# Second feed-forward block: high and low activation halves stored side by side, so one 512-column product per weight tile replaces two 256-column ones

A Trainium2 kernel in Tile, reviewed for correctness before it was run.

## The reference

~~~python
import math
import jax, jax.numpy as jnp
from jax import lax
import numpy as np
D_MODEL = 1024
BATCH = 1
SEQ = 256
DEPTH = 1
SSM_GROUP = 16
N_SSM_GROUPS = 32
SSM_WIDTH = SSM_GROUP * N_SSM_GROUPS
SSM_STATE = 64
DT_MIN = 0.001
DT_MAX = 0.1
N_HEADS = 8
HEAD_DIM = 64
ATTN_WIDTH = N_HEADS * HEAD_DIM
MOBA_BLOCK = 256
MOBA_TOPK = 3
Q_CHUNK = 128
ROPE_THETA = 10000.0
D_FF = 2816
RMS_EPS = 1e-6
NEG_INF = -1e30
IN_WIDTH = SSM_WIDTH + 3 * ATTN_WIDTH + 2 * D_MODEL
kernel_name = "hybrid_s5_moba_macaron_block"
def rmsnorm(x, gain):
    xf = x.astype(jnp.float32)
    inv = lax.rsqrt(jnp.mean(xf * xf, axis=-1, keepdims=True) + RMS_EPS)
    return (xf * inv).astype(x.dtype) * gain
def swiglu(h, w_gate, w_up, w_down):
    return (jax.nn.silu(h @ w_gate) * (h @ w_up)) @ w_down
def rotary(x):
    L = x.shape[1]
    pos = jnp.arange(L, dtype=jnp.float32)
    inv_freq = ROPE_THETA ** (-jnp.arange(0, HEAD_DIM, 2, dtype=jnp.float32) / HEAD_DIM)
    ang = pos[:, None] * inv_freq[None, :]
    cos = jnp.cos(ang)[None, :, None, :].astype(x.dtype)
    sin = jnp.sin(ang)[None, :, None, :].astype(x.dtype)
    x1, x2 = jnp.split(x, 2, axis=-1)
    return jnp.concatenate([x1 * cos - x2 * sin, x2 * cos + x1 * sin], axis=-1)
def _complex_linear_combine(e1, e2):
    a1r, a1i, b1r, b1i = e1
    a2r, a2i, b2r, b2i = e2
    ar = a2r * a1r - a2i * a1i
    ai = a2r * a1i + a2i * a1r
    br = a2r * b1r - a2i * b1i + b2r
    bi = a2r * b1i + a2i * b1r + b2i
    return (ar, ai, br, bi)
def s5_mixer(u, a_re, a_im, b_re, b_im, c_re, c_im, d, log_dt):
    Bsz, L, _ = u.shape
    ug = u.astype(jnp.float32).reshape(Bsz, L, N_SSM_GROUPS, SSM_GROUP)
    dt = jnp.exp(log_dt.astype(jnp.float32))[:, None]
    ar = a_re.astype(jnp.float32)
    ai = a_im.astype(jnp.float32)
    mag = jnp.exp(ar * dt)
    abar_r = mag * jnp.cos(ai * dt)
    abar_i = mag * jnp.sin(ai * dt)
    den = ar * ar + ai * ai
    nr = abar_r - 1.0
    ni = abar_i
    fr = ((nr * ar + ni * ai) / den)[..., None]
    fi = ((ni * ar - nr * ai) / den)[..., None]
    br = b_re.astype(jnp.float32)
    bi = b_im.astype(jnp.float32)
    bbar_r = fr * br - fi * bi
    bbar_i = fr * bi + fi * br
    bu_r = jnp.einsum('blgh,gph->blgp', ug, bbar_r)
    bu_i = jnp.einsum('blgh,gph->blgp', ug, bbar_i)
    a_r = jnp.broadcast_to(abar_r, bu_r.shape)
    a_i = jnp.broadcast_to(abar_i, bu_i.shape)
    _, _, xr, xi = lax.associative_scan(_complex_linear_combine, (a_r, a_i, bu_r, bu_i), axis=1)
    y = (jnp.einsum('blgp,ghp->blgh', xr, c_re.astype(jnp.float32))
         - jnp.einsum('blgp,ghp->blgh', xi, c_im.astype(jnp.float32))
         + d.astype(jnp.float32).reshape(N_SSM_GROUPS, SSM_GROUP) * ug)
    return y.reshape(Bsz, L, SSM_WIDTH).astype(u.dtype)
def moba_attention(q, k, v):
    Bsz, H, L, Dh = q.shape
    nb = -(-L // MOBA_BLOCK)
    pad = nb * MOBA_BLOCK - L
    kp = jnp.pad(k, ((0, 0), (0, 0), (0, pad), (0, 0)))
    vp = jnp.pad(v, ((0, 0), (0, 0), (0, pad), (0, 0)))
    kb = kp.reshape(Bsz, H, nb, MOBA_BLOCK, Dh)
    vb = vp.reshape(Bsz, H, nb, MOBA_BLOCK, Dh)
    kmean = jnp.mean(kb.astype(jnp.float32), axis=3)
    ksel = min(MOBA_TOPK, nb)
    scale = HEAD_DIM ** -0.5
    bi = jnp.arange(Bsz)[:, None, None, None]
    hi = jnp.arange(H)[None, :, None, None]
    blk_ids = jnp.arange(nb)
    def chunk(c):
        q0 = c * Q_CHUNK
        qc = lax.dynamic_slice_in_dim(q, q0, Q_CHUNK, axis=2)
        cur = q0 // MOBA_BLOCK
        gate = jnp.einsum('bhqd,bhnd->bhqn', qc.astype(jnp.float32), kmean)
        gate = jnp.where(blk_ids < cur, gate, NEG_INF)
        _, idx = lax.top_k(gate, ksel)
        valid = idx < cur
        kg = kb[bi, hi, idx]
        vg = vb[bi, hi, idx]
        s_sel = jnp.einsum('bhqd,bhqskd->bhqsk', qc, kg).astype(jnp.float32) * scale
        s_sel = jnp.where(valid[..., None], s_sel, NEG_INF).reshape(Bsz, H, Q_CHUNK, ksel * MOBA_BLOCK)
        k_own = lax.dynamic_slice_in_dim(kp, cur * MOBA_BLOCK, MOBA_BLOCK, axis=2)
        v_own = lax.dynamic_slice_in_dim(vp, cur * MOBA_BLOCK, MOBA_BLOCK, axis=2)
        s_own = jnp.einsum('bhqd,bhkd->bhqk', qc, k_own).astype(jnp.float32) * scale
        qpos = q0 + jnp.arange(Q_CHUNK)
        kpos = cur * MOBA_BLOCK + jnp.arange(MOBA_BLOCK)
        s_own = jnp.where(kpos[None, :] <= qpos[:, None], s_own, NEG_INF)
        p = jax.nn.softmax(jnp.concatenate([s_sel, s_own], axis=-1), axis=-1)
        p_sel = p[..., :ksel * MOBA_BLOCK].reshape(Bsz, H, Q_CHUNK, ksel, MOBA_BLOCK).astype(v.dtype)
        p_own = p[..., ksel * MOBA_BLOCK:].astype(v.dtype)
        return (jnp.einsum('bhqsk,bhqskd->bhqd', p_sel, vg)
                + jnp.einsum('bhqk,bhkd->bhqd', p_own, v_own))
    outs = lax.map(chunk, jnp.arange(L // Q_CHUNK))
    return outs.transpose(1, 0, 3, 2, 4).reshape(Bsz, L, H * Dh)
def hybrid_mixer(h, w_in, a_re, a_im, b_re, b_im, c_re, c_im, d, log_dt,
                 glu_w, glu_b, w_branch_ssm, w_branch_attn, w_out):
    Bsz, L, _ = h.shape
    proj = h @ w_in
    offs = np.cumsum([SSM_WIDTH, ATTN_WIDTH, ATTN_WIDTH, ATTN_WIDTH, D_MODEL]).tolist()
    u, q, k, v, g_ssm, g_attn = jnp.split(proj, offs, axis=-1)
    y_ssm = jax.nn.gelu(s5_mixer(u, a_re, a_im, b_re, b_im, c_re, c_im, d, log_dt))
    y_ssm = y_ssm * jax.nn.sigmoid(y_ssm @ glu_w + glu_b)
    branch_a = y_ssm @ w_branch_ssm
    q = rotary(q.reshape(Bsz, L, N_HEADS, HEAD_DIM)).transpose(0, 2, 1, 3)
    k = rotary(k.reshape(Bsz, L, N_HEADS, HEAD_DIM)).transpose(0, 2, 1, 3)
    v = v.reshape(Bsz, L, N_HEADS, HEAD_DIM).transpose(0, 2, 1, 3)
    branch_b = moba_attention(q, k, v) @ w_branch_attn
    merged = jax.nn.sigmoid(g_ssm) * branch_a + jax.nn.sigmoid(g_attn) * branch_b
    return merged @ w_out
def setup_inputs(seed: int = 0) -> dict:
    key = jax.random.key(seed)
    ks = iter(jax.random.split(key, 40))
    def nrm(shape, scale):
        return jax.random.normal(next(ks), shape, jnp.float32) * scale
    def gain(shape):
        return 1.0 + nrm(shape, 0.01)
    G, P, Hg = N_SSM_GROUPS, SSM_STATE, SSM_GROUP
    a_im_base = jnp.pi * jnp.arange(P, dtype=jnp.float32)
    return {
        "x": nrm((BATCH, SEQ, D_MODEL), 1.0),
        "ffn1_norm": gain((DEPTH, D_MODEL)),
        "ffn1_w_gate": nrm((DEPTH, D_MODEL, D_FF), D_MODEL ** -0.5),
        "ffn1_w_up": nrm((DEPTH, D_MODEL, D_FF), D_MODEL ** -0.5),
        "ffn1_w_down": nrm((DEPTH, D_FF, D_MODEL), D_FF ** -0.5),
        "mix_norm": gain((DEPTH, D_MODEL)),
        "w_in": nrm((DEPTH, D_MODEL, IN_WIDTH), D_MODEL ** -0.5),
        "ssm_a_re": -0.5 + nrm((DEPTH, G, P), 0.01),
        "ssm_a_im": a_im_base + nrm((DEPTH, G, P), 0.01),
        "ssm_b_re": nrm((DEPTH, G, P, Hg), (2.0 * Hg) ** -0.5),
        "ssm_b_im": nrm((DEPTH, G, P, Hg), (2.0 * Hg) ** -0.5),
        "ssm_c_re": nrm((DEPTH, G, Hg, P), (2.0 * P) ** -0.5),
        "ssm_c_im": nrm((DEPTH, G, Hg, P), (2.0 * P) ** -0.5),
        "ssm_d": nrm((DEPTH, SSM_WIDTH), 1.0),
        "ssm_log_dt": jax.random.uniform(next(ks), (DEPTH, G), jnp.float32, math.log(DT_MIN), math.log(DT_MAX)),
        "glu_w": nrm((DEPTH, SSM_WIDTH, SSM_WIDTH), SSM_WIDTH ** -0.5),
        "glu_b": nrm((DEPTH, SSM_WIDTH), 0.01),
        "w_branch_ssm": nrm((DEPTH, SSM_WIDTH, D_MODEL), SSM_WIDTH ** -0.5),
        "w_branch_attn": nrm((DEPTH, ATTN_WIDTH, D_MODEL), ATTN_WIDTH ** -0.5),
        "w_out": nrm((DEPTH, D_MODEL, D_MODEL), D_MODEL ** -0.5),
        "ffn2_norm": gain((DEPTH, D_MODEL)),
        "ffn2_w_gate": nrm((DEPTH, D_MODEL, D_FF), D_MODEL ** -0.5),
        "ffn2_w_up": nrm((DEPTH, D_MODEL, D_FF), D_MODEL ** -0.5),
        "ffn2_w_down": nrm((DEPTH, D_FF, D_MODEL), D_FF ** -0.5),
        "final_norm": gain((D_MODEL,)),
    }
def reference(x, ffn1_norm, ffn1_w_gate, ffn1_w_up, ffn1_w_down, mix_norm, w_in,
              ssm_a_re, ssm_a_im, ssm_b_re, ssm_b_im, ssm_c_re, ssm_c_im, ssm_d, ssm_log_dt,
              glu_w, glu_b, w_branch_ssm, w_branch_attn, w_out,
              ffn2_norm, ffn2_w_gate, ffn2_w_up, ffn2_w_down, final_norm):
    for l in range(DEPTH):
        h = rmsnorm(x, ffn1_norm[l])
        x = x + 0.5 * swiglu(h, ffn1_w_gate[l], ffn1_w_up[l], ffn1_w_down[l])
        h = rmsnorm(x, mix_norm[l])
        x = x + hybrid_mixer(h, w_in[l], ssm_a_re[l], ssm_a_im[l], ssm_b_re[l], ssm_b_im[l],
                             ssm_c_re[l], ssm_c_im[l], ssm_d[l], ssm_log_dt[l],
                             glu_w[l], glu_b[l], w_branch_ssm[l], w_branch_attn[l], w_out[l])
        h = rmsnorm(x, ffn2_norm[l])
        x = x + 0.5 * swiglu(h, ffn2_w_gate[l], ffn2_w_up[l], ffn2_w_down[l])
    return rmsnorm(x, final_norm)
_drawn_inputs = setup_inputs
def setup_inputs(seed=0):
    import zlib
    import numpy as np
    out = dict(_drawn_inputs(seed))
    spreads = {}
    factors = {'ffn1_norm': 8.0,
     'mix_norm': 8.0,
     'ssm_a_re': 64.0,
     'ssm_a_im': 41.36,
     'ssm_b_re': 60.816,
     'ssm_b_im': 59.384,
     'ssm_c_re': 59.76,
     'ssm_c_im': 59.6,
     'ssm_log_dt': 43.208,
     'glu_b': 200.0,
     'ffn2_norm': 199.436,
     'final_norm': 184.773}
    for name, (base, spread) in spreads.items():
        noise = np.random.default_rng([zlib.crc32(name.encode()), seed]).standard_normal(out[name].shape)
        drawn = base * np.exp(spread * noise) if base else spread * noise
        out[name] = __import__('jax').numpy.asarray(drawn.astype(out[name].dtype))
    for name, factor in factors.items():
        out[name] = (out[name] * factor).astype(out[name].dtype)
    return out
~~~

## The kernel before

This version passed the check below.

~~~python
import math
from contextlib import ExitStack
import numpy as np
import concourse.bass as bass
import concourse.tile as tile
from concourse import mybir
from concourse._compat import with_exitstack
F32 = mybir.dt.float32
F32R = mybir.dt.float32r
I32 = mybir.dt.int32
AF = mybir.ActivationFunctionType
ALU = mybir.AluOpType
AX = mybir.AxisListType
PSUM = bass.MemoryType.PSUM
T = 256
D = 1024
KD = D // 128
FF = 2816
KF = FF // 128
SW = 512
NH = 8
HD = 64
NGP = 16
NC = 64
UT = 8
VW = 2 * NH * (HD + 1) + 48
RB = 5
FH1, FH2 = 2, 1
SLACK = 64
X_AT = (48, 48, 48)
A_AT = (48, 0, 0)
BG_FROM = 12
RMS_EPS = 1e-6
NEG = -1e30
MAGIC = 12582912.0
TWO_PI = 2.0 * math.pi
C1 = 6.28125
C2 = math.floor((TWO_PI - C1) * 2.0 ** 18) / 2.0 ** 18
C3 = TWO_PI - C1 - C2
PI_LO = 3.1415925
TURN = 6.283185
EXP_C = [1.9875691500e-4, 1.3981999507e-3, 8.3334519073e-3, 4.1665795894e-2, 1.6666665459e-1, 5.0000001201e-1, 1.0]
RSQRT_MAGIC = float(0x5F1FFFF9)
RSQRT_A = 0.703952253
RSQRT_B = 2.38924456
_COLS = {}
_off = 0
for _n, _w in (("ident", 128), ("mask", 128), ("cos", T), ("sin", T), ("chunk", NC), ("eye32", 32),
               ("glub", 4), ("d", 4), ("are", NGP), ("aim", NGP), ("ldt", NGP)):
    _COLS[_n] = (_off, _off + _w)
    _off += _w
CONST_W = _off
@with_exitstack
def hybrid_layer(ctx: ExitStack, tc: tile.TileContext, xT, wst, consts, bc, out):
    nc = tc.nc
    V, S, G, PE = nc.vector, nc.scalar, nc.gpsimd, nc.tensor
    NU = wst.shape[0]
    cp = ctx.enter_context(tc.tile_pool(name="cp", bufs=1))
    ring = ctx.enter_context(tc.tile_pool(name="ring", bufs=RB))
    stg = ctx.enter_context(tc.tile_pool(name="stg", bufs=4))
    ev = ctx.enter_context(tc.tile_pool(name="ev", bufs=2))
    ev.tile([128, 16], F32, name="shift", bufs=1)
    ps_m = ctx.enter_context(tc.tile_pool(name="ps_m", bufs=3, space=PSUM))
    ps_s = ctx.enter_context(tc.tile_pool(name="ps_s", bufs=2, space=PSUM))
    ps_a = ctx.enter_context(tc.tile_pool(name="ps_a", bufs=3, space=PSUM))
    ctx.enter_context(tc.manual_schedule())
    def tt(out, a, b, op=ALU.mult, eng=None):
        (eng or V).tensor_tensor(out=out, in0=a, in1=b, op=op)
    def ts(out, a, s1, op0, s2=None, op1=None, eng=None):
        if op1 is None:
            (eng or V).tensor_scalar(out=out, in0=a, scalar1=s1, scalar2=None, op0=op0)
        else:
            (eng or V).tensor_scalar(out=out, in0=a, scalar1=s1, scalar2=s2, op0=op0, op1=op1)
    def stt(out, a, s, b, op0, op1):
        V.scalar_tensor_tensor(out=out, in0=a, scalar=s, in1=b, op0=op0, op1=op1)
    def act(out, a, func=AF.Copy, **kw):
        S.activation(out=out, in_=a, func=func, **kw)
    xg = cp.tile([128, 4 * KD + KD * T], F32, name="xg")
    gn = xg[:, 0:4 * KD].rearrange("p (a k) -> p a k", a=4)
    x = xg[:, 4 * KD:].rearrange("p (k t) -> p k t", k=KD)
    cst = cp.tile([128, CONST_W], F32, name="cst")
    def const(n):
        return cst[:, _COLS[n][0]:_COLS[n][1]]
    ident = const("ident")
    ones = cp.tile([128, 128], F32, name="ones")
    V.memset(ones, 1.0)
    warm = cp.tile([128, 1], F32, name="warm")
    act(warm, ones[:, 0:1], AF.Silu)
    halfpi = cp.tile([128, 1], F32, name="halfpi")
    V.memset(halfpi, math.pi / 2)
    inv = cp.tile([128, T], F32, name="inv")
    inv_tm = cp.tile([128, 2], F32, name="inv_tm")
    nrm = cp.tile([128, 2, 2], F32, name="nrm")
    acc = cp.tile([128, T], F32, name="acc")
    def warm_up(n):
        ps = ps_s.tile([128, 128], F32, name="wps", tag="s5")
        for _ in range(n):
            PE.matmul(ps, ones, ones, start=True, stop=True)
    staged, split = {}, {}
    state = {"load": 0, "hi": 0, "lo": 0, "at": -1, "hold": (3, 5)}
    LA = RB - 1
    def cuts(n):
        return [0, 256, 512, 1024] if n == 0 else [0, 512, 1024] if n <= 3 else [0, 1024]
    def load(n, i):
        if i == 0:
            staged[n] = stg.tile([128, UT * 128], F32, name="stage", tag="stage")
        c = slice(*cuts(n)[i:i + 2])
        nc.sync.dma_start(out=staged[n][:, c], in_=wst[n, :, c])
    def hi(n, i):
        if i == 0:
            split[n] = [ring.tile([128, UT * 128], F32R, name="wh", tag="wh"), None]
            split.pop(n - RB, None)
        c = slice(*cuts(n)[i:i + 2])
        act(split[n][0][:, c], staged[n][:, c])
    def lo(n, i):
        if i == 0:
            split[n][1] = ring.tile([128, UT * 128], F32R, name="wl", tag="wl")
        c = slice(*cuts(n)[i:i + 2])
        tt(split[n][1][:, c], staged[n][:, c], split[n][0][:, c], ALU.subtract)
    def load_to(u):
        while state["load"] <= min(u, NU - 1):
            load(state["load"], 0)
            state["load"] += 1
    def split_hi(u):
        while state["hi"] <= min(u, NU - 1):
            load_to(state["hi"])
            hi(state["hi"], 0)
            state["hi"] += 1
    def split_lo(u):
        while state["lo"] <= min(u, NU - 1):
            split_hi(state["lo"])
            lo(state["lo"], 0)
            staged.pop(state["lo"])
            state["lo"] += 1
    deferred = []
    hooks = {}
    def ahead(u):
        split_hi(u + LA)
        split_lo(u + LA - 1)
        load_to(u + LA + 2)
        while deferred:
            deferred.pop(0)()
        if u in hooks:
            hooks.pop(u)()
    def weight(n, cnt=1):
        u, s = divmod(n, UT)
        if u > state["at"]:
            state["at"] = u
            if u not in state["hold"]:
                ahead(u)
        h, lo = split[u]
        return h[:, s * 128:(s + cnt) * 128], lo[:, s * 128:(s + cnt) * 128]
    pos = [0]
    def mm3(ps, n, xh, xl, start, stop):
        wh, wl = weight(n)
        PE.matmul(ps, wh, xh, start=start, stop=False)
        PE.matmul(ps, wh, xl, start=False, stop=False)
        PE.matmul(ps, wl, xh, start=False, stop=stop)
    def gemm(xh, xl, nk, ps=None, side={}):
        if ps is None:
            ps = ps_m.tile([128, T], F32, name="mm", tag="mm")
        for k in range(nk):
            mm3(ps, pos[0] + k, xh[:, k, :], xl[:, k, :], k == 0, k == nk - 1)
            if k in side:
                side[k]()
        pos[0] += nk
        return ps
    xhl = cp.tile([128, 2 * KD * T + SLACK], F32R, name="xhl")
    def placed(t, n, o):
        return [t[:, o + i * n * T:o + (i + 1) * n * T].rearrange("p (k t) -> p k t", k=n) for i in range(2)]
    xv = [placed(xhl, KD, o) for o in X_AT]
    def split_x(k, g):
        xh, xl = xv[g]
        act(xh[:, k, :], x[:, k, :], scale=gn[:, g, k:k + 1])
        stt(xl[:, k, :], x[:, k, :], gn[:, g, k:k + 1], xh[:, k, :], ALU.mult, ALU.subtract)
    squares = []
    def add_squares():
        while squares:
            tt(acc, acc, squares.pop(0), ALU.add)
    def square(k, first):
        add_squares()
        dst = acc if first else ev.tile([128, T], F32, name="sq", tag="sq")
        act(dst, x[:, k, :], AF.Square)
        if not first:
            squares.append(dst)
    def gram(t, y, v):
        for i in range(2):
            c = slice(i, i + 1)
            stt(t[:, c], y[:, c], y[:, c], v[:, c], ALU.mult, ALU.mult)
    def norm(pool=ps_a, tag="at", diag=True, between=None):
        ps = [pool.tile([128, 1], F32, name="nps", tag=tag) for _ in range(2)]
        terms = [acc] + squares
        squares.clear()
        for n, a in enumerate(terms):
            if between and n == len(terms) - 1:
                between()
            for i in range(2):
                for o in (0, 64):
                    PE.matmul(ps[i][o:o + 64, :], a[:, i * 128 + o:i * 128 + o + 64], ones[:, 0:1],
                              start=n == 0, stop=n == len(terms) - 1)
        v, t, y = nrm[:, 0, :], nrm[:, 1, :], inv_tm
        for i in range(2):
            ts(v[:, i:i + 1], ps[i], 1.0 / D, ALU.mult, RMS_EPS, ALU.add)
        ts(y.bitcast(I32), v.bitcast(I32), -0.5, ALU.mult, RSQRT_MAGIC, ALU.add)
        gram(t, y, v)
        stt(y, t, RSQRT_B, y, ALU.subtract, ALU.mult)
        gram(t, y, v)
        ts(v, t, -0.375 * RSQRT_A ** 5, ALU.mult, 1.25 * RSQRT_A ** 3, ALU.add)
        tt(v, v, t)
        stt(y, v, 1.875 * RSQRT_A, y, ALU.subtract, ALU.mult)
        if diag:
            diags.append(ev.tile([128, 2, 128], F32, name="dg", tag="sq"))
            for i in range(2):
                ts(diags[0][:, i, :], ident, y[:, i:i + 1], ALU.mult)
    diags = []
    def spread(pool=ps_a, tag="at", copy=V.tensor_copy):
        ps = pool.tile([128, T], F32, name="ips", tag=tag)
        PE.matmul(ps, ones, diags.pop().rearrange("p a b -> p (a b)"), start=True, stop=True)
        copy(inv, ps)
        return ps
    def psum(i):
        if i % 2:
            return ps_a.tile([128, T], F32, name="mma", tag="at")
        return ps_m.tile([128, T], F32, name="mm", tag="mm")
    def ffn(pool, bg, parts, norm_at, done, g):
        kh = KF // parts
        xh, xl = xv[g]
        for f in range(parts):
            ahl = pool.tile([128, 2 * kh * T + SLACK], F32R, name="ahl", tag="ahl")
            ah, al = placed(ahl, kh, A_AT[g])
            def finish(j, gs, up):
                tt(gs, gs, up)
                act(ah[:, j, :], gs)
                deferred.append(lambda o=al[:, j, :], a=gs, b=ah[:, j, :]: tt(o, a, b, ALU.subtract))
            def gated(gp):
                gs = ev.tile([128, T], F32, name="gs", tag="gs", bufs=3)
                tt(gs, gp, inv)
                act(gs, gs, AF.Silu)
                return gs
            for j in range(kh):
                if f == 0 and j < 2:
                    if j == 0:
                        first = [psum(i) for i in range(4)]
                        for k in range(KD):
                            for i in range(4):
                                mm3(first[i], pos[0], xh[:, k, :], xl[:, k, :], k == 0, k == KD - 1)
                                pos[0] += 1
                            if k == norm_at:
                                norm(ps_s, "s5")
                                if state["at"] in state["hold"]:
                                    ahead(state["at"])
                    if j == 0:
                        continue
                    gate = gemm(xh, xl, KD, psum(0))
                else:
                    if f > 0 or j > 2:
                        gate = gemm(xh, xl, KD, psum(0))
                        gs, side = gated(gate), {}
                        if f > 0 or j < kh - 2:
                            bg()
                    else:
                        def catch_up():
                            spread(ps_s, "s5", act)
                            for i in range(2):
                                finish(i, gated(first[2 * i]), first[2 * i + 1])
                            if state["at"] in state["hold"]:
                                ahead(state["at"])
                        side = {1: catch_up}
                    up = gemm(xh, xl, KD, psum(1), side)
                    if side:
                        gs = gated(gate)
                    finish(j, gs, up)
                if f > 0 or j < kh - 2:
                    bg()
            for m in range(KD):
                ps = gemm(ah, al, kh)
                t = ev.tile([128, T], F32, name="dn", tag="sg")
                stt(t, ps, 0.5, inv, ALU.mult, ALU.mult)
                tt(x[:, m, :], t, x[:, m, :], ALU.add)
                if f == parts - 1:
                    done(m)
                bg()
    def s5_build(pool, tab):
        bct = pool.tile([128, 4, NGP, 16], F32, name="bct")
        def fetch():
            nc.sync.dma_start(out=cst[:, 128:], in_=consts[:, 128:])
            nc.sync.dma_start(out=bct, in_=bc.rearrange("p (a g n) -> p a g n", a=4, g=NGP))
        hooks[2] = fetch
        br, bi, cr, ci = (bct[:, i] for i in range(4))
        sm = pool.tile([128, 48, NGP], F32, name="sm")
        ki = pool.tile([128, NGP], I32, name="ki")
        names = {}
        def s(n):
            if n not in names:
                names[n] = len(names)
            return sm[:, names[n], :]
        def pts(out, a, s1, op0, s2=None, op1=None):
            ts(out, a, s1, op0, s2, op1, eng=G)
        def ptt(out, a, b, op=ALU.mult):
            tt(out, a, b, op, eng=G)
        def pstt(out, a, s1, b, op0, op1):
            pts(s("tmp"), a, s1, op0)
            ptt(out, s("tmp"), b, op1)
        def exp(dst, src):
            a, b, r, p = s("ea"), s("eb"), s("er"), s("ep")
            pts(a, src, 88.0, ALU.min, -87.0, ALU.max)
            pts(b, a, 1.0 / math.log(2.0), ALU.mult, MAGIC, ALU.add)
            pts(b, b, MAGIC, ALU.subtract)
            pstt(r, b, -0.693359375, a, ALU.mult, ALU.add)
            pstt(r, b, 2.12194440e-4, r, ALU.mult, ALU.add)
            pts(p, r, EXP_C[0], ALU.mult)
            for c in EXP_C[1:]:
                pstt(p, p, c, r, ALU.add, ALU.mult)
            pts(p, p, 1.0, ALU.add)
            pts(ki, b, 127.0, ALU.add, 8388608.0, ALU.mult)
            ptt(dst, p, ki.bitcast(F32))
        def reduce(dst, src, t):
            pts(t, src, 1.0 / TWO_PI, ALU.mult, MAGIC, ALU.add)
            pts(t, t, MAGIC, ALU.subtract)
            pstt(dst, t, -C1, src, ALU.mult, ALU.add)
            pstt(dst, t, -C2, dst, ALU.mult, ALU.add)
            pstt(dst, t, -C3, dst, ALU.mult, ALU.add)
        yield
        are, aim = const("are"), const("aim")
        dt, y, t = s("dt"), s("y"), s("t")
        exp(dt, const("ldt"))
        ptt(t, aim, dt)
        reduce(y, t, s("k"))
        phi = s("phi")
        pts(t, y, 4.0, ALU.mult)
        reduce(phi, t, s("k"))
        pts(y, y, PI_LO, ALU.min, -PI_LO, ALU.max)
        u, uh, ul = s("u"), s("uh"), s("ul")
        pts(u, phi, 1.0 / TWO_PI, ALU.mult)
        pts(uh, u, 48.0, ALU.add)
        pts(uh, uh, 48.0, ALU.subtract)
        ptt(ul, u, uh, ALU.subtract)
        yk = s("yk")
        ptt(t, are, dt)
        mag = s("mag")
        exp(mag, t)
        den = s("den")
        ptt(den, are, are)
        ptt(t, aim, aim)
        ptt(den, den, t, ALU.add)
        sn, cs = s("sn"), s("cs")
        yield
        act(yk, y, AF.Abs)
        act(sn, y, AF.Sin)
        act(cs, yk, AF.Sin, scale=-1.0, bias=halfpi)
        m2, m4 = s("m2"), s("m4")
        ptt(m2, mag, mag)
        ptt(m4, m2, m2)
        pr, pi = {}, {}
        for d in range(1, 5):
            pr[d], pi[d] = s(f"pr{d}"), s(f"pi{d}")
        ptt(pr[1], mag, cs)
        ptt(pi[1], mag, sn)
        def cmul(o, a, b):
            ptt(s("q1"), pr[a], pr[b])
            ptt(s("q2"), pi[a], pi[b])
            ptt(s("q3"), pr[a], pi[b])
            ptt(s("q4"), pi[a], pr[b])
            ptt(pr[o], s("q1"), s("q2"), ALU.subtract)
            ptt(pi[o], s("q3"), s("q4"), ALU.add)
        nr, fr, fi = s("nr"), s("fr"), s("fi")
        V.reciprocal(out=den, in_=den)
        pts(nr, pr[1], -1.0, ALU.add)
        ptt(s("q1"), nr, are)
        ptt(s("q2"), pi[1], aim)
        ptt(s("q3"), pi[1], are)
        ptt(s("q4"), nr, aim)
        ptt(s("q1"), s("q1"), s("q2"), ALU.add)
        ptt(s("q3"), s("q3"), s("q4"), ALU.subtract)
        ptt(fr, s("q1"), den)
        ptt(fi, s("q3"), den)
        cmul(2, 1, 1)
        cmul(3, 2, 1)
        cmul(4, 2, 2)
        npr, npi = {}, {}
        for d in range(1, 5):
            npr[d], npi[d] = s(f"npr{d}"), s(f"npi{d}")
            pts(npr[d], pr[d], -1.0, ALU.mult)
            pts(npi[d], pi[d], -1.0, ALU.mult)
        shape = [128, NGP, NC]
        t1 = pool.tile(shape, F32, name="t1", tag="t1")
        t2 = pool.tile(shape, F32, name="t2", tag="t2")
        ch = const("chunk")[:, None, :].to_broadcast(shape)
        C = tab.tile(shape, F32, name="rotc", tag="rotc")
        Sn = tab.tile(shape, F32, name="rots", tag="rots")
        tt(C, uh[:, :, None].to_broadcast(shape), ch)
        yield
        tt(Sn, ul[:, :, None].to_broadcast(shape), ch)
        yield
        tt(t1, C, Sn, ALU.add)
        yield
        ts(t1, t1, MAGIC, ALU.add, MAGIC, ALU.subtract)
        yield
        tt(t1, C, t1, ALU.subtract)
        yield
        tt(t1, t1, Sn, ALU.add)
        yield
        act(t2, t1, AF.Abs)
        act(Sn, t1, AF.Sin, scale=TURN)
        act(C, t2, AF.Sin, scale=-TURN, bias=halfpi)
        M4 = tab.tile([128, VW], F32, name="m4t", tag="m4t")[:, 0:NGP * NC].rearrange("p (g c) -> p g c", g=NGP)
        act(M4, m4[:, :, None].to_broadcast(shape))
        G.memset(M4[:, :, 0:1], 0.0)
        yield
        w = [128, NGP, 16]
        tmp = {e: [pool.tile(w, F32, name=f"tmp{i}{n}") for i in range(2)] for n, e in ((0, V), (1, G))}
        def cpair(dst, ar, ai, br_, bi_, op, eng):
            a1, a2 = tmp[eng]
            tt(a1, ar, br_[:, :, None].to_broadcast(w), eng=eng)
            tt(a2, ai, bi_[:, :, None].to_broadcast(w), eng=eng)
            tt(dst, a1, a2, op, eng=eng)
        def widen(dst, src, g, **kw):
            o, c = slice(64 * g, 64 * g + 64), slice(16 * g, 16 * g + 16)
            act(dst[o, ..., c], src[o], **kw)
        bb = [pool.tile(w, F32, name=f"bb{i}") for i in range(2)]
        bbw = [pool.tile([128, NGP, 32], F32, name=f"bbw{i}") for i in range(2)]
        Rt = [tab.tile([128, NGP, 128], F32, name=f"rt{i}", tag=f"rt{i}") for i in range(2)]
        CA = [tab.tile([128, NGP, 5, 32], F32, name=f"ca{i}") for i in range(2)]
        Tt = tab.tile([128, NGP, 4, 32], F32, name="tt")
        Rw = pool.tile([128, NGP, 4, 32], F32, name="rw")
        for t in (Tt, Rw, *bbw, *CA):
            G.memset(t, 0.0)
        Cc = pool.tile([128, NGP, 4, 16], F32, name="cc", tag="t1")
        Rc = pool.tile([128, NGP, 4, 16], F32, name="rc", tag="t2")
        def fill_c(part):
            for e in range(1, 5):
                cpair(Cc[:, :, e - 1, :], cr, ci, (pr, npi)[part][e], (pi, npr)[part][e],
                      (ALU.subtract, ALU.add)[part], G)
        def widen_c(part):
            for g in range(2):
                widen(CA[part][:, :, 1:5, :], Cc, g)
                yield
            for g in range(2):
                widen(CA[part][:, :, 0, :], (cr, ci)[part], g, scale=(1.0, -1.0)[part])
            yield
        def fill_r(part):
            for e in range(1, 4):
                cpair(Rc[:, :, 3 - e, :], bb[0], bb[1], (pr, pi)[part][e], (pi, pr)[part][e],
                      (ALU.subtract, ALU.add)[part], V)
                yield
        def widen_r(part):
            for g in range(2):
                widen(Rw, Rc, g)
                yield
        def turn_r(part):
            for b in range(4):
                ps = ps_s.tile([128, 4, 128], F32, name="rps", tag="s5")
                for i in range(4):
                    PE.transpose(ps[:, i, :], Rw[:, 4 * b + i].rearrange("p a b -> p (a b)"), ident)
                act(Rt[part][:, 4 * b:4 * b + 4, :], ps)
                if b % 2 == 1:
                    rest = ps_a.tile([64, 1], F32, name="rest", tag="at")
                    PE.matmul(rest, ones[:, 0:64], ones[:, 0:1], start=True, stop=True)
                    yield
        fill_c(0)
        cpair(bb[0], br, bi, fr, fi, ALU.subtract, V)
        yield
        cpair(bb[1], bi, br, fr, fi, ALU.add, V)
        yield
        for part in range(2):
            for g in range(2):
                widen(bbw[part], bb[part], g)
            yield
        for part in range(2):
            act(Rc[:, :, 3, :], bb[part])
            yield from fill_r(part)
            yield from widen_c(part)
            if part == 0:
                fill_c(1)
            yield from widen_r(part)
            yield
            yield from turn_r(part)
        kps = ps_s.tile([128, 4, 128], F32, name="kps", tag="s5")
        for j in range(4):
            for part in range(2):
                for q in range(4):
                    PE.matmul(kps[32 * q:32 * q + 32, j, :], bbw[part][:, 4 * j + q, :],
                              CA[part][:, 4 * j + q, 0:4, :].rearrange("p a b -> p (a b)"),
                              start=part == 0, stop=part == 1)
        yield
        ed = pool.tile([128, 4, 32], F32, name="ed")
        tt(ed, const("eye32")[:, None, :].to_broadcast([128, 4, 32]),
           const("d")[:, :, None].to_broadcast([128, 4, 32]))
        tt(kps[:, :, 0:32], kps[:, :, 0:32], ed, ALU.add)
        yield
        Tv = Tt.rearrange("p (j q) t n -> p j q (t n)", q=4)
        for q in range(4):
            for sh in range(4):
                act(Tv[32 * sh:32 * sh + 32, :, q, 32 * sh:128], kps[32 * q:32 * q + 32, :, 0:128 - 32 * sh])
            yield
        tab_out.update(C=C, S=Sn, M4=M4, Rt=Rt, CA=CA, T=Tt)
    tab_out = {}
    def mixer(pool, tab):
        xh, xl = xv[1]
        C, Sn, M4, Rt, CA, Tt = (tab_out[n] for n in ("C", "S", "M4", "Rt", "CA", "T"))
        def token_major(name, side):
            acc2 = [ps_m.tile([128, 512], F32, name=name, tag="mm") for _ in range(2)]
            for k in range(KD):
                wh, wl = weight(pos[0], 4)
                for i in range(2):
                    sl = slice(i * 128, (i + 1) * 128)
                    PE.matmul(acc2[i], xh[:, k, sl], wh, start=k == 0, stop=False)
                    PE.matmul(acc2[i], xh[:, k, sl], wl, start=False, stop=False)
                    PE.matmul(acc2[i], xl[:, k, sl], wh, start=False, stop=k == KD - 1)
                pos[0] += 4
                if k in side:
                    side[k]()
            return acc2
        up = token_major("up", {2: norm})
        cosi, sini = const("cos"), const("sin")
        U = pool.tile([128, NGP, 2, 32], F32, name="U")
        for i in range(2):
            us = pool.tile([128, 512], F32, name="us5", tag="us5", bufs=2)
            act(us, up[i], scale=inv_tm[:, i:i + 1])
            V.transpose(out=U[:, :, i, :], in_=us.rearrange("p (g n) -> p g n", g=NGP))
        Uc = U.rearrange("p g i c -> p g (i c)")
        Wr = pool.tile([128, NGP, NC], F32, name="Wr", tag="Wr")
        Wi = pool.tile([128, NGP, NC], F32, name="Wi", tag="Wi")
        W2r, W2i = Wr, Wi
        X = tab.tile([128, 2, NGP, NC], F32, name="X", tag="rt0")
        Xr, Xi = X[:, 0], X[:, 1]
        G.memset(Xr[:, :, 0:1], 0.0)
        G.memset(Xi[:, :, 0:1], 0.0)
        def enter_state(h):
            sl = slice(8 * h, 8 * h + 8)
            bp = [(ps_a if h else ps_s).tile([128, 8, NC], F32, name="bps", tag="at" if h else "s5") for _ in range(2)]
            for g2 in range(2):
                o = slice(64 * g2, 64 * g2 + 64)
                for gp in range(8):
                    for part in range(2):
                        PE.matmul(bp[part][o, gp, :], Rt[part][:, 8 * h + gp, o], Uc[:, 8 * h + gp, :],
                                  start=True, stop=True)
            t1 = pool.tile([128, 8, NC], F32, name="z1", tag="z1", bufs=2)
            t2 = pool.tile([128, 8, NC], F32, name="z2", tag="z2", bufs=2)
            tt(t1, bp[0], C[:, sl])
            tt(t2, bp[1], Sn[:, sl])
            tt(Wr[:, sl], t1, t2, ALU.add)
            t1 = pool.tile([128, 8, NC], F32, name="z1", tag="z1", bufs=2)
            t2 = pool.tile([128, 8, NC], F32, name="z2", tag="z2", bufs=2)
            tt(t1, bp[1], C[:, sl])
            tt(t2, bp[0], Sn[:, sl])
            tt(Wi[:, sl], t1, t2, ALU.subtract)
        def flat(a):
            return a.rearrange("p g c -> p (g c)")
        def scan(h):
            sl = slice(8 * h, 8 * h + 8)
            for a, b in ((Wr, W2r), (Wi, W2i)):
                V.tensor_tensor_scan(out=flat(b[:, sl]), data0=flat(M4[:, sl]), data1=flat(a[:, sl]), initial=0.0,
                                     op0=ALU.mult, op1=ALU.add)
        def leave_state(h, part):
            sl = slice(8 * h, 8 * h + 8)
            n = NC - 1
            dst, a, b, op = ((Xr, W2r, W2i, ALU.subtract), (Xi, W2i, W2r, ALU.add))[part]
            t1 = pool.tile([128, 8, NC], F32, name="z1", tag="z1", bufs=2)
            t2 = pool.tile([128, 8, NC], F32, name="z2", tag="z2", bufs=2)
            tt(t1[:, :, 0:n], a[:, sl, 0:n], C[:, sl, 0:n])
            tt(t2[:, :, 0:n], b[:, sl, 0:n], Sn[:, sl, 0:n])
            tt(dst[:, sl, 1:NC], t1[:, :, 0:n], t2[:, :, 0:n], op)
        yt = {}
        def s5_out(j):
            yp = ps_s.tile([128, 4, 4, 32], F32, name="yps", tag="s5")
            ypf = yp.rearrange("p g t n -> p g (t n)")
            for gg in range(4):
                for term in range(3):
                    for par in range(2):
                        gp = 2 * (4 * j + gg) + par
                        if term == 0:
                            l, r = Xr[:, gp, :], CA[0][:, gp, 1:5, :]
                        elif term == 1:
                            l, r = Xi[:, gp, :], CA[1][:, gp, 1:5, :]
                        else:
                            l, r = Uc[:, gp, :], Tt[:, gp]
                        PE.matmul(ypf[64 * par:64 * par + 64, gg, :], l, r.rearrange("p a b -> p (a b)"),
                                  start=term == 0, stop=term == 2)
            yg = pool.tile([128, 4, 4, 32], F32, name="yg", tag="us5", bufs=2)
            act(yg.rearrange("p t g n -> p g t n"), yp, AF.Gelu_apprx_tanh)
            return yg
        def s5_turn(j, yg):
            if j == 0:
                yhl = tab.tile([128, 2, 4, T], F32R, name="yhl", tag="rt1")
                yt["h"], yt["l"] = yhl[:, 0], yhl[:, 1]
                yt["f"] = pool.tile([128, 4, T], F32, name="yf")
            yp = ps_s.tile([128, 4, 2, 2, 32], F32, name="ytp", tag="s5")
            for t in range(4):
                PE.transpose(yp[:, t].rearrange("p a i c -> p (a i c)"), yg[:, t].rearrange("p g n -> p (g n)"), ident)
            sl = slice(2 * j, 2 * j + 2)
            for i in range(2):
                act(yt["f"][:, sl, i * 128:(i + 1) * 128].rearrange("p a (t c) -> p a t c", t=4),
                    yp[:, :, :, i, :].rearrange("p t a c -> p a t c"))
            act(yt["h"][:, sl, :], yt["f"][:, sl, :])
            tt(yt["l"][:, sl, :], yt["f"][:, sl, :], yt["h"][:, sl, :], ALU.subtract)
        q = pool.tile([128, 4, T], F32, name="q")
        k = pool.tile([128, 4, T], F32, name="k")
        def project(dst, m):
            act(dst[:, m, :], gemm(xh, xl, KD))
        def rope(y):
            a, b = y[:, 0:2, :], y[:, 2:4, :]
            c, sn = (w[:, None, :].to_broadcast([128, 2, T]) for w in (cosi, sini))
            t = [pool.tile([128, 2, T], F32, name="r", tag="z" + n, bufs=2) for n in "1212"]
            tt(t[0], a, c)
            tt(t[1], b, sn)
            tt(t[2], b, c)
            tt(t[3], a, sn)
            tt(a, t[0], t[1], ALU.subtract)
            tt(b, t[2], t[3], ALU.add)
        mask = const("mask")
        at = {}
        pts, pqs, outs, ygs = {}, {}, {}, {}
        def score(p):
            sps = [ps_s.tile([128, 3, 128], F32, name="sps", tag="s5") for _ in range(2)]
            for blk, qs, ks in ((slice(0, 1), slice(0, 128), slice(0, 128)), (slice(1, 3), slice(128, 256), slice(0, 256))):
                for part in range(2):
                    for e in range(2):
                        h = 2 * p + e
                        r = slice(32 * (h % 4), 32 * (h % 4) + 32)
                        i = 2 * part + h // 4
                        PE.matmul(sps[e][:, blk, :].rearrange("p a b -> p (a b)"), q[r, i, qs], k[r, i, ks],
                                  start=part == 0, stop=part == 1)
            for e in range(2):
                sp = sps[e]
                dg = sp[:, 0:3:2, :]
                tt(dg, dg, mask[:, None, :].to_broadcast([128, 2, 128]), ALU.add)
                mx = ev.tile([128, 2], F32, name="mx", tag="mx")
                V.tensor_reduce(out=mx[:, 0:1], in_=sp[:, 0, :], axis=AX.X, op=ALU.max)
                V.tensor_reduce(out=mx[:, 1:2], in_=sp[:, 1:3, :].rearrange("p a b -> p (a b)"), axis=AX.X, op=ALU.max)
                ts(mx, mx, -0.125, ALU.mult)
                pt = pool.tile([128, 3, 128], F32, name="pt", tag="pt", bufs=3)
                act(pt[:, 0, :], sp[:, 0, :], AF.Exp, scale=0.125, bias=mx[:, 0:1])
                act(pt[:, 1:3, :], sp[:, 1:3, :], AF.Exp, scale=0.125, bias=mx[:, 1:2])
                pts[2 * p + e] = pt
        def turn(p):
            for h in (2 * p, 2 * p + 1):
                pt = pts.pop(h)
                pp = ps_a.tile([128, 3, 128], F32, name="ptp", tag="at")
                for b in range(3):
                    PE.transpose(pp[:, b, :], pt[:, b, :], ident)
                pqs[h] = pool.tile([128, 3, 128], F32, name="pq", tag="pq", bufs=3)
                act(pqs[h], pp)
        def weigh(p):
            op = ps_a.tile([128, 2, 2, HD + 1], F32, name="ops", tag="at")
            for e in range(2):
                h = 2 * p + e
                pq = pqs.pop(h)
                for b, i, j in ((0, 0, 0), (1, 1, 0), (2, 1, 1)):
                    PE.matmul(op[:, i, e, :], pq[:, b, :], v[:, j, h, :], start=j == 0, stop=b != 1)
            sm = ev.tile([128, 2, 2], F32, name="sme", tag="sme")
            V.reciprocal(out=sm, in_=op[:, :, :, HD])
            outs[p] = ev.tile([128, 2, 2, HD], F32, name="av", tag="sg")
            tt(outs[p], op[:, :, :, 0:HD], sm[:, :, :, None].to_broadcast([128, 2, 2, HD]))
        def turn_out(p):
            ot = ps_a.tile([128, T], F32, name="ots", tag="at")
            o = outs.pop(p)
            for i in range(2):
                PE.transpose(ot[:, i * 128:(i + 1) * 128], o[:, i].rearrange("p e d -> p (e d)"), ident)
            act(oh[:, p, :], ot)
            tt(ol[:, p, :], ot, oh[:, p, :], ALU.subtract)
        sgb = pool.tile([128, KD, T], F32, name="sgb")
        project(q, 0)
        spread(ps_s, "s5")
        tt(cosi, cosi, inv)
        tt(sini, sini, inv)
        project(q, 1)
        enter_state(0)
        project(q, 2)
        scan(0)
        project(q, 3)
        enter_state(1)
        rope(q)
        project(k, 0)
        project(k, 1)
        scan(1)
        project(k, 2)
        project(k, 3)
        rope(k)
        vp = token_major("vp", {5: lambda: leave_state(0, 0)})
        v = tab.tile([128, VW], F32, name="vsb", tag="m4t")[:, 0:2 * NH * (HD + 1)].rearrange(
            "p (i h d) -> p i h d", i=2, h=NH)
        G.memset(v[:, :, :, HD:], 1.0)
        for i in range(2):
            act(v[:, i, :, 0:HD], vp[i].rearrange("p (h d) -> p h d", h=NH), scale=inv_tm[:, i:i + 1])
        leave_state(0, 1)
        def attend(m):
            if m % 2 == 0:
                if 0 <= m - 2 < NH:
                    turn((m - 2) // 2)
                if m < NH:
                    score(m // 2)
                if 0 <= m - 4 < NH:
                    turn_out((m - 4) // 2)
            elif 0 <= m - 3 < NH:
                weigh((m - 3) // 2)
        oh = ol = None
        for m in range(8):
            ps = gemm(xh, xl, KD)
            tt(sgb[:, m, :], ps, inv)
            if m == 4:
                oh = tab.tile([128, 4, T], F32R, name="oh", tag="rotc")
                ol = tab.tile([128, 4, T], F32R, name="ol", tag="rots")
            attend(m)
            if m in (1, 3):
                leave_state(1, m // 2)
            if m == 7:
                for j in range(2):
                    ygs[j] = s5_out(j)
        gs = {}
        def gate(m):
            ps = gemm(xh, xl, KD)
            gs[m] = ev.tile([128, T], F32, name="gs", tag="gs", bufs=3)
            tt(gs[m], ps, inv)
            act(gs[m], gs[m], AF.Sigmoid)
        def open_gate(m):
            act(sgb[:, m, :], sgb[:, m, :], AF.Sigmoid)
        gate(0)
        attend(8)
        for j in range(2):
            s5_turn(j, ygs[j])
        gate(1)
        attend(9)
        zh = pool.tile([128, 4, T], F32R, name="zh", tag="Wr")
        zl = pool.tile([128, 4, T], F32R, name="zl", tag="Wi")
        for m in range(4):
            ps = gemm(yt["h"], yt["l"], 4, psum(m))
            if m == 1:
                attend(10)
            sg = ev.tile([128, T], F32, name="sg", tag="sg")
            act(sg, ps, AF.Sigmoid, bias=const("glub")[:, m:m + 1])
            tt(sg, sg, yt["f"][:, m, :])
            act(zh[:, m, :], sg)
            tt(zl[:, m, :], sg, zh[:, m, :], ALU.subtract)
            if m > 0:
                open_gate(m - 1)
        for m in range(8):
            if m < 5:
                open_gate(m + 3)
            ps = gemm(oh, ol, 4, psum(m))
            tt(sgb[:, m, :], sgb[:, m, :], ps)
        mh = tab.tile([128, KD, T], F32R, name="mh", tag="rt0")
        ml = tab.tile([128, KD, T], F32R, name="ml", tag="rt1")
        for m in range(8):
            if m > 1:
                gate(m)
            ps = gemm(zh, zl, 4)
            t = gs.pop(m)
            tt(t, t, ps)
            tt(sgb[:, m, :], t, sgb[:, m, :], ALU.add)
            act(mh[:, m, :], sgb[:, m, :])
            tt(ml[:, m, :], sgb[:, m, :], mh[:, m, :], ALU.subtract)
        late = [psum(0), psum(1)]
        for ks in (range(KD - 1), range(KD - 1, KD)):
            for ps in late:
                for k in ks:
                    mm3(ps, pos[0], mh[:, k, :], ml[:, k, :], k == 0, k == KD - 1)
                    pos[0] += 1
        for m in range(8):
            ps = late[m] if m < 2 else gemm(mh, ml, KD, psum(m))
            tt(x[:, m, :], ps, x[:, m, :], ALU.add)
            split_x(m, 2)
            square(m, m == 0)
    def load_x(k0, k1):
        c = slice(0 if k0 == 0 else 4 * KD + k0 * T, 4 * KD + k1 * T)
        nc.sync.dma_start(out=xg[:, c], in_=xT[:, c])
    warm_up(7)
    load_x(0, 1)
    load(0, 0)
    load(0, 1)
    load_x(1, 2)
    load(0, 2)
    load_x(2, 4)
    load(1, 0)
    load(1, 1)
    load_x(4, 6)
    load(2, 0)
    load(2, 1)
    load_x(6, 8)
    load(3, 0)
    load(3, 1)
    nc.sync.dma_start(out=ident, in_=consts[:, 0:128])
    for k, parts in ((0, ((0, 0), (0, 1))), (1, ((0, 2),)), (2, ((1, 0),)), (3, ((1, 1),)), (4, ((2, 0),)), (5, ((2, 1),)),
                     (6, ((3, 0),)), (7, ((3, 1),))):
        split_x(k, 0)
        for n, i in parts:
            hi(n, i)
            lo(n, i)
        square(k, k == 0)
    state.update(load=4, hi=4, lo=4)
    def idle():
        pass
    with tc.tile_pool(name="tab", bufs=1) as tab:
        with tc.tile_pool(name="f1", bufs=1) as f1:
            gen = s5_build(f1, tab)
            next(gen)
            def after_ffn1(m):
                split_x(m, 1)
                square(m, m == 0)
            calls = [0]
            def bg():
                calls[0] += 1
                if calls[0] > BG_FROM:
                    next(gen, None)
            ffn(f1, bg, FH1, 6, after_ffn1, 0)
            for _ in gen:
                pass
        with tc.tile_pool(name="mx", bufs=1) as mxp:
            mixer(mxp, tab)
    with tc.tile_pool(name="f2", bufs=1) as f2:
        last = f2.tile([128, T], F32, name="last")
        def after_ffn2(m):
            if m < KD - 1:
                square(m, m == 0)
            else:
                tt(last, x[:, m, :], x[:, m, :])
                squares.append(last)
            act(x[:, m, :], x[:, m, :], scale=gn[:, 3, m:m + 1])
        ffn(f2, idle, FH2, 4, after_ffn2, 2)
        turned = [[(ps_m if i == 0 else ps_s).tile([128, 512], F32, name="tps", tag="mm" if i == 0 else "s5")
                   for h in range(2)] for i in range(2)]
        def turn_x(m):
            for i in range(2):
                o = 128 * (m % 4)
                PE.transpose(turned[i][m // 4][:, o:o + 128], x[:, m, i * 128:(i + 1) * 128], ident)
        norm(diag=False, between=lambda: [turn_x(m) for m in range(4)])
        for m in range(4, KD):
            turn_x(m)
        for h in range(2):
            o = f2.tile([128, 2, 512], F32, name=f"out{h}")
            act(o[:, 0, :], turned[0][h], scale=inv_tm[:, 0:1])
            ts(o[:, 1, :], turned[1][h], inv_tm[:, 1:2], ALU.mult)
            nc.sync.dma_start(out=out.rearrange("(i p) d -> p i d", i=2)[:, :, 512 * h:512 * h + 512], in_=o)
def _perm():
    col = np.arange(T)
    i, r = np.divmod(col, 128)
    s, c = np.divmod(r, 32)
    return i * 128 + 4 * c + s
def _feature_perm():
    f = np.arange(SW)
    ft, r = np.divmod(f, 128)
    j, par = np.divmod(ft, 2)
    gg, n = np.divmod(r, 32)
    gp = 2 * (4 * j + gg) + par
    return gp * 32 + n
def _tiles(w):
    k, n = w.shape
    return w.reshape(k // 128, 128, n // 128, 128).transpose(0, 2, 1, 3)
def kernel(**inputs):
    import concourse.bacc as _bacc
    from concourse.bass_utils import run_bass_kernel_spmd as _run
    a = {n: np.asarray(v) for n, v in inputs.items()}
    perm, fp = _perm(), _feature_perm()
    def cols(w):
        t = _tiles(w)
        return t.transpose(1, 0, 2, 3).reshape(-1, 128, 128)
    def rows(w):
        return _tiles(w).reshape(-1, 128, 128)
    def swiglu_w(n, parts):
        kh = KF // parts
        g, u = _tiles(a[n + "_w_gate"][0]), _tiles(a[n + "_w_up"][0])
        gu = np.stack([g.transpose(1, 0, 2, 3), u.transpose(1, 0, 2, 3)], axis=1)
        dn = a[n + "_w_down"][0]
        seq = []
        for f in range(parts):
            part = gu[f * kh:(f + 1) * kh]
            if f == 0:
                seq.append(part[:2].transpose(2, 0, 1, 3, 4).reshape(-1, 128, 128))
                part = part[2:]
            seq += [part.reshape(-1, 128, 128), cols(dn[f * kh * 128:(f + 1) * kh * 128])]
        return seq
    wi = a["w_in"][0]
    o = np.cumsum([0, SW, NH * HD, NH * HD, NH * HD, D, D])
    wu, wq, wk, wv, wgs, wga = (wi[:, o[i]:o[i + 1]] for i in range(6))
    hp = np.arange(NH * HD).reshape(NH, 2, HD // 2).transpose(1, 0, 2).reshape(-1)
    glu = a["glu_w"][0][fp][:, fp]
    wo = cols(a["w_out"][0]).reshape(KD, KD, 128, 128)
    gates = cols(wgs).reshape(KD, KD, 128, 128)
    branch = cols(a["w_branch_ssm"][0][fp]).reshape(KD, 4, 128, 128)
    mixed = []
    for m in range(KD):
        mixed += [gates[m], branch[m]] if m > 1 else [branch[m]]
    stream = swiglu_w("ffn1", FH1) + [
        rows(wu), cols(wq[:, hp]), cols(wk[:, hp]), rows(wv), cols(wga), gates[0], gates[1], cols(glu),
        cols(a["w_branch_attn"][0])] + mixed + [wo[0, :-1], wo[1, :-1], wo[:2, -1]] + list(wo[2:]) + swiglu_w("ffn2", FH2)
    wst = np.concatenate(stream, axis=0)
    nu = wst.shape[0] // UT
    wst = np.ascontiguousarray(wst.reshape(nu, UT, 128, 128).transpose(0, 2, 1, 3)).reshape(nu, 128, UT * 128)
    xT = a["x"][0][perm].T.reshape(KD, 128, T).transpose(1, 0, 2).reshape(128, -1)
    gains = np.concatenate([a[n].reshape(KD, 128).T for n in ("ffn1_norm", "mix_norm", "ffn2_norm", "final_norm")], axis=1)
    pos = perm.astype(np.float32)
    freq = (np.float32(10000.0) ** (-np.arange(0, HD, 2, dtype=np.float32) / np.float32(HD))).astype(np.float32)
    ang = (pos[None, :] * freq[:, None]).astype(np.float32)
    cos, sin = np.cos(ang), np.sin(ang)
    p128 = perm[:128]
    mask = np.where(p128[None, :] <= p128[:, None], np.float32(0.0), np.float32(NEG))
    def pairs(w):
        return np.broadcast_to(w, (NGP * 2, 64)).reshape(NGP, 128).T
    parts = {
        "ident": np.eye(128), "mask": mask, "cos": np.tile(cos, (4, 1)),
        "sin": np.tile(sin, (4, 1)), "chunk": np.broadcast_to(np.arange(NC), (128, NC)),
        "eye32": np.tile(np.eye(32), (4, 1)), "glub": a["glu_b"][0][fp].reshape(4, 128).T,
        "d": a["ssm_d"][0].reshape(4, 128).T, "are": pairs(a["ssm_a_re"][0]), "aim": pairs(a["ssm_a_im"][0]),
        "ldt": pairs(a["ssm_log_dt"][0][:, None]),
    }
    consts = np.concatenate([parts[n].astype(np.float32) for n in _COLS], axis=1)
    def paired(w):
        return w.reshape(NGP, 128, 16).transpose(1, 0, 2).reshape(128, -1)
    bc = np.concatenate([paired(a["ssm_b_re"][0]), paired(a["ssm_b_im"][0]),
                         paired(a["ssm_c_re"][0].transpose(0, 2, 1)), paired(a["ssm_c_im"][0].transpose(0, 2, 1))], axis=1)
    host = {"xT": np.concatenate([gains, xT], axis=1), "wst": wst, "consts": consts, "bc": bc}
    nc = _bacc.Bacc("TRN2", target_bir_lowering=False, num_devices=1)
    arrays, args = {}, []
    for n, v in host.items():
        v = np.ascontiguousarray(v, dtype=np.float32)
        arrays[f"in_{n}_dram"] = v
        args.append(nc.dram_tensor(f"in_{n}_dram", v.shape, F32, kind="ExternalInput").ap())
    args.append(nc.dram_tensor("out_0_dram", (T, D), F32, kind="ExternalOutput").ap())
    with tile.TileContext(nc) as tc:
        hybrid_layer(tc, *args)
    r = _run(nc, [arrays], core_ids=[0])
    got = r.results[0]["out_0_dram"]
    y = np.empty((T, D), np.float32)
    y[perm] = got
    return y.reshape(1, T, D)
~~~

## The change

Each split-precision product needs three terms: high weight by high activation, high weight by low activation, and low weight by high activation. For the second feed-forward block the change stores each activation tile's high and low parts next to each other, so that one 512-column matmul with the high weight yields two terms in the two halves of a PSUM bank. The low weight then adds its term to the first half only. A `fold` step copies the second half to SBUF on ScalarE and adds the first half on VectorE before the result is used; the last down-projection tile keeps the old three-matmul path.

~~~diff
--- before.py
+++ after.py
@@ -155,8 +155,24 @@
         wh, wl = weight(n)
         PE.matmul(ps, wh, xh, start=start, stop=False)
         PE.matmul(ps, wh, xl, start=False, stop=False)
         PE.matmul(ps, wl, xh, start=False, stop=stop)
+    def mmw(ps, n, y, start, stop):
+        wh, wl = weight(n)
+        def high():
+            PE.matmul(ps, wh, y, start=start, stop=stop)
+        if start:
+            high()
+        PE.matmul(ps[:, 0:T], wl, y[:, 0:T], start=False, stop=False)
+        if not start:
+            high()
+    def gemmw(y, nk, ps, side={}):
+        for k in range(nk):
+            mmw(ps, pos[0] + k, y[:, k, :], k == 0, k == nk - 1)
+            if k in side:
+                side[k]()
+        pos[0] += nk
+        return ps
     def gemm(xh, xl, nk, ps=None, side={}):
         if ps is None:
             ps = ps_m.tile([128, T], F32, name="mm", tag="mm")
         for k in range(nk):
@@ -167,9 +183,14 @@
         return ps
     xhl = cp.tile([128, 2 * KD * T + SLACK], F32R, name="xhl")
     def placed(t, n, o):
         return [t[:, o + i * n * T:o + (i + 1) * n * T].rearrange("p (k t) -> p k t", k=n) for i in range(2)]
-    xv = [placed(xhl, KD, o) for o in X_AT]
+    def paired(t, n, o):
+        return t[:, o:o + 2 * n * T].rearrange("p (k t) -> p k t", k=n)
+    def halves(y):
+        return y[:, :, 0:T], y[:, :, T:]
+    xw = paired(xhl, KD, X_AT[2])
+    xv = [placed(xhl, KD, o) for o in X_AT[:2]] + [halves(xw)]
     def split_x(k, g):
         xh, xl = xv[g]
         act(xh[:, k, :], x[:, k, :], scale=gn[:, g, k:k + 1])
         stt(xl[:, k, :], x[:, k, :], gn[:, g, k:k + 1], xh[:, k, :], ALU.mult, ALU.subtract)
@@ -217,45 +238,63 @@
         ps = pool.tile([128, T], F32, name="ips", tag=tag)
         PE.matmul(ps, ones, diags.pop().rearrange("p a b -> p (a b)"), start=True, stop=True)
         copy(inv, ps)
         return ps
-    def psum(i):
+    def psum(i, w=T):
         if i % 2:
-            return ps_a.tile([128, T], F32, name="mma", tag="at")
-        return ps_m.tile([128, T], F32, name="mm", tag="mm")
+            return ps_a.tile([128, w], F32, name="mma", tag="at")
+        return ps_m.tile([128, w], F32, name="mm", tag="mm")
     def ffn(pool, bg, parts, norm_at, done, g):
         kh = KF // parts
         xh, xl = xv[g]
         for f in range(parts):
             ahl = pool.tile([128, 2 * kh * T + SLACK], F32R, name="ahl", tag="ahl")
-            ah, al = placed(ahl, kh, A_AT[g])
+            if g == 2:
+                aw = paired(ahl, kh, A_AT[g])
+                ah, al = halves(aw)
+            else:
+                ah, al = placed(ahl, kh, A_AT[g])
+            def fold(ps):
+                if g < 2:
+                    return ps
+                c = pool.tile([128, T], F32, name="fold", tag="fold", bufs=4)
+                act(c, ps[:, T:])
+                tt(c, ps[:, 0:T], c, ALU.add)
+                return c
+            def product(i, side={}):
+                if g < 2:
+                    return gemm(xh, xl, KD, psum(i), side)
+                return gemmw(xw, KD, psum(i, 2 * T), side)
             def finish(j, gs, up):
-                tt(gs, gs, up)
+                tt(gs, gs, fold(up))
                 act(ah[:, j, :], gs)
                 deferred.append(lambda o=al[:, j, :], a=gs, b=ah[:, j, :]: tt(o, a, b, ALU.subtract))
             def gated(gp):
                 gs = ev.tile([128, T], F32, name="gs", tag="gs", bufs=3)
-                tt(gs, gp, inv)
+                tt(gs, fold(gp), inv)
                 act(gs, gs, AF.Silu)
                 return gs
             for j in range(kh):
                 if f == 0 and j < 2:
                     if j == 0:
-                        first = [psum(i) for i in range(4)]
+                        first = [psum(i, T if g < 2 else 2 * T) for i in range(4)]
                         for k in range(KD):
                             for i in range(4):
-                                mm3(first[i], pos[0], xh[:, k, :], xl[:, k, :], k == 0, k == KD - 1)
+                                if g < 2:
+                                    mm3(first[i], pos[0], xh[:, k, :], xl[:, k, :], k == 0, k == KD - 1)
+                                else:
+                                    mmw(first[i], pos[0], xw[:, k, :], k == 0, k == KD - 1)
                                 pos[0] += 1
                             if k == norm_at:
                                 norm(ps_s, "s5")
                                 if state["at"] in state["hold"]:
                                     ahead(state["at"])
                     if j == 0:
                         continue
-                    gate = gemm(xh, xl, KD, psum(0))
+                    gate = product(0)
                 else:
                     if f > 0 or j > 2:
-                        gate = gemm(xh, xl, KD, psum(0))
+                        gate = product(0)
                         gs, side = gated(gate), {}
                         if f > 0 or j < kh - 2:
                             bg()
                     else:
@@ -265,16 +304,19 @@
                                 finish(i, gated(first[2 * i]), first[2 * i + 1])
                             if state["at"] in state["hold"]:
                                 ahead(state["at"])
                         side = {1: catch_up}
-                    up = gemm(xh, xl, KD, psum(1), side)
+                    up = product(1, side)
                     if side:
                         gs = gated(gate)
                     finish(j, gs, up)
                 if f > 0 or j < kh - 2:
                     bg()
             for m in range(KD):
-                ps = gemm(ah, al, kh)
+                if g < 2 or m == KD - 1:
+                    ps = gemm(ah, al, kh)
+                else:
+                    ps = fold(gemmw(aw, kh, psum(0, 2 * T)))
                 t = ev.tile([128, T], F32, name="dn", tag="sg")
                 stt(t, ps, 0.5, inv, ALU.mult, ALU.mult)
                 tt(x[:, m, :], t, x[:, m, :], ALU.add)
                 if f == parts - 1:
~~~

## The check

The check is the build for the chip, then a run in the instruction-level simulator with its race detector on. The run must end, and the outputs must be finite and agree with the reference within bounds. The ways it can end:

A. it passes
B. a data race: two accesses to the same memory (SBUF, PSUM or DRAM) that nothing orders, a PSUM bank conflict among them
C. a semaphore race: a wait that different increments can meet, or an increment or clear that is not ordered with a wait and can change what the wait sees
D. deadlock or hang: instructions wait on each other for ever, whether the build finds the cycle, the simulator stops, or the run times out
E. NaN or inf turns up in an output or on the way
F. wrong values: finite, but they differ from the reference by more than the check allows
G. a read of memory that was never written or still holds another tile's data, or an access out of bounds
H. the build refuses the kernel: no space, an operand or instruction that the hardware rules do not allow, or a check of the builder such as low-precision accumulation
I. the chip stops the program with an error

## The review, before the run

**Accumulation in PSUM.** This is the riskiest place. `mmw` at k = 0 issues `high()` first with `start=True`. It writes all 512 columns, so every column is overwritten and has its written-bit set. The low product then adds into `ps[:, 0:T]` with `start=False`.

For later k the low product goes first and `high()` last, so `stop=True` falls on a matmul that covers the whole tile. KD = 8 and kh = 22, so start and stop never meet on one k. No second start hits the bank in between, which matters because the Trainium skill's PSUM page says a first matmul clears bits over the whole bank.

The opening loop interleaves four groups. `psum(i, 2*T)` puts i = 0, 2 in `ps_m` and 1, 3 in `ps_a`, one full bank each, so they cannot clear one another.

**Sizes.** 512 fp32 columns are exactly one 2 KiB bank. A 512-column F32R moving operand is already used by `token_major`. The PSUM count stays 3 + 2 + 3 = 8 banks, and the tags `mm` and `at` already held 512-wide tiles.

**Layout.** `xw` spans 48 to 48 + 8·512 = 4144 of 4160 elements. `aw` spans 0 to 11264 of 11328. `halves` gives `[:, :, 0:T]` and `[:, :, T:]`. `split_x(k, 2)` and `finish` write through these views, and `gemmw` reads `y[:, k, :]`, which is exactly the high and low parts of the same k. The final `gemm(ah, al, kh)` uses the same views.

**Reuse of `xhl`.** The new layout overlaps the mixer's layout differently: `split_x(0, 2)` overwrites the old high tiles 0 and 1. Every mixer read of `xv[1]` (the last is `gate(7)`) is issued before the final loop that calls `split_x(m, 2)`. It is one tile, so overlap tracking orders the writes after those reads.

**Uninitialised low half.** The `al` write is deferred until the next `ahead`. Units hold 8 weight tiles and the held units 3 and 5 are long past, so the flush comes within 8 tiles of the last `finish`. `aw[:, 20]` and `aw[:, 21]` are first read at k = 20 and 21 of m = 0. The old code read `al` at the same k.

**`fold`.** `act(c, ps[:, T:])` reads the bank on ScalarE, and `tt(c, ps[:, 0:T], c, ALU.add)` reads it on VectorE. The second needs `c` from the first, so the two bank reads are ordered. VectorE has one PSUM input only, as the skill's PSUM page requires. The in-place output has the same shape.

**Slots and deadlock.** The `fold` tag has four slots, and each tile is consumed by the next VectorE instruction or two, before another rotation can need it. `catch_up` makes four folds, each consumed at once. At j = 1 and 2, `first` holds two slots in each of `ps_m` and `ps_a`, and the pending gate and up take the third, as before. The weight ring still splits high to u + 4 and low to u + 3 with five slots.

**Waits.** The wide matmul now depends on both the ScalarE and VectorE halves. The scheduler generates these waits, and both writers precede the matmul in code order.

**SBUF.** The persistent pools take about 96 KB per partition. `f2` takes about 45.3 + 1 + 8 + 4 = 58 KB, and `tab` and `mx` are closed by then. It fits.

**Numerics.** The same three terms are summed, with the cross term accumulated separately in fp32 and added once. Both halves are written as F32R. No term is dropped or doubled: width-T results come only from `gemm` and are not folded when m = KD − 1.

**First block.** For g < 2, `fold` returns its argument, and `product` calls the old `gemm` with the same PSUM choice.

**Least trust.** The low product accumulates into half of a region opened as 512 columns. A strict group check in the simulator could object, but the written-bit rules allow it.

A 93%, B 1%, C 0.5%, D 1%, E 0.5%, F 1.5%, G 1%, H 1.4%, I 0.1%

Forecast: A.

## The result

The version passed the check. It also gave the right result on a Trainium2 chip.

## Why

The version passed the simulator check and was right on the chip. No run with a part left out is shown, so the reasons below come from the code and the skill pages.

**Opening the bank.** At k = 0, `mmw` calls `high()` first. That matmul has `start=True` and covers all 512 columns, so both halves hold fresh data before anything adds to them. The low-weight product `PE.matmul(ps[:, 0:T], wl, y[:, 0:T], start=False, stop=False)` then adds to the first half only.

For every later k, the low product precedes `high()`, so the final matmul carries `stop` over the whole tile. With the two matmuls swapped at k = 0, `high()` would have overwritten the low product just written, and one term would have been lost. That variant is not run.

**No second clear in the bank.** The Trainium skill's page "PSUM — Partial Sum Buffer" says an opening matmul clears bits over the whole 2 KiB bank. The four interleaved groups in `first` each take a full bank: two in `ps_m` and two in `ps_a`. Within one group the two halves share a single start. Opening each half with its own start would have cleared the other half's bits; whether sums were lost would depend on the order. That variant is not run either.

**The three terms.** Columns 0 to 255 collect high by high plus low weight by high activation. Columns 256 to 511 collect high weight by low activation. `fold` adds the two halves once. Every wide product goes through `fold`: `gated` folds the gate, `finish` folds the up product, and the down loop folds `gemmw`. The last down tile uses `gemm`, which is T wide and is not folded. A consumer that read only the first half of a wide product would have lost the low-activation term; that variant is not run.

**Two engines on one bank.** `act(c, ps[:, T:])` reads on ScalarE. `tt(c, ps[:, 0:T], c, ALU.add)` reads the same bank on VectorE, but it needs `c`, so it follows. It also has only one PSUM input. Adding the two PSUM halves in a single VectorE `tt`, one half as each input, would break the one-PSUM-input rule on that page.

**Low activations in time.** `finish` defers the `al` write until `ahead` runs. The weight stream before the second block is 528 + 400 = 928 tiles, or 116 whole units. Gate and up then use 352 tiles, or 44 units. The first weight of the down loop therefore opens a new unit, and `weight` calls `ahead` before that matmul is issued. Column block 21 is written in code order before any read. Held units 3 and 5 are far behind.

**Reuse of `xhl`.** The new tile 0 covers old high tiles 0 and 1. All mixer reads of `xv[1]`, the last in `gate(7)`, stand before the loop that calls `split_x(m, 2)`. It is one tile, so its accesses are tracked together.

**Slots.** PSUM stays at 3 + 2 + 3 banks, and 512 fp32 columns fill exactly one. While `first` is live, `ps_m` and `ps_a` each have one slot left, which the next gate and up take. The `fold` tag has four slots, and each tile's readers stand in code order right after its writer.

**What is not settled.** The runs do not show how much error margin remains. They also do not isolate which ordering is essential.

## On a chip

The check counts a PSUM bank conflict as a data race, so the pass speaks to collisions as far as the simulator models them. Written-bits left by an earlier kernel are chip state that the check does not name. Here the code orders the two reads in `fold` through `c` and opens each wide group with a full-width start, and a chip run also gave the right result. Repeated runs are not shown.

## The review in hindsight

The forecast was right. The deciding step was the finding that "`mmw` at k = 0 issues `high()` first with `start=True`", together with "No second start hits the bank in between". Those two close one place where the change could have silently lost a term.

The doubt kept to the end, that a strict group check "could object" to adding into half of an opened region, is answered by the pass: no such objection was raised.

One step was looser than it needed to be. The review says the flush of the deferred low half "comes within 8 tiles of the last `finish`". Counting the weight stream puts it at the first weight of the down loop, because 928 and 352 are both multiples of 8. The looser bound was still enough, since column blocks 20 and 21 are first read at k = 20 and 21.

## What to carry to other kernels

When two accumulations are merged into one wider PSUM group, check that the first matmul covers every column and carries the only start, and that narrower products only add afterwards. A start clears bits over the whole bank in the quadrants it writes, so count starts per bank and quadrant, not per column range. Then follow every consumer of the wide result: each must combine both halves exactly once, with the reads of one bank and quadrant by different engines ordered, here by the wait that Tile adds for `c`. Recheck deferred writes as well, because a wide read needs both halves ready at once.
